# A change to a kernel

A Trainium2 kernel in raw Bass. Each change is traced through the code before it is run; then its result is given, and at the end why.

## The inputs

From the reference program:

~~~python
D_MODEL = 1024
BATCH = 1
SEQ = 512
DEPTH = 1
DEC_BATCH = 8
DEC_SEQ = 1
PAST_LEN = 2048
PAGE_SIZE = 128
HEAD_DIM = 64
N_HEADS = D_MODEL // HEAD_DIM
N_KV = 4
HPG = N_HEADS // N_KV
CMP_STRIDE = 16
CMP_BLOCK = 2 * CMP_STRIDE
CMP_HIDDEN = HEAD_DIM
SEL_BLOCK = 64
N_SELECT = 16
WINDOW = 512
Q_BLOCK = 128
S5_WIDTH = D_MODEL // 2
S5_CH = 16
S5_GROUPS = S5_WIDTH // S5_CH
S5_STATE = 64
D_FF = 4 * D_MODEL
D_Q = N_HEADS * HEAD_DIM
D_KV = N_KV * HEAD_DIM
D_IN = D_Q + 6 * D_KV + 3 * N_HEADS + S5_WIDTH + 2 * D_MODEL
SPLITS = [D_Q, D_Q + 6 * D_KV, D_Q + 6 * D_KV + 3 * N_HEADS, D_Q + 6 * D_KV + 3 * N_HEADS + S5_WIDTH]
EPS = 1e-6
NEG = -1e30
FORCE = 1e4
WIN_CACHE = min(WINDOW, PAST_LEN)
N_PAGES = PAST_LEN // PAGE_SIZE
N_PHYS = DEC_BATCH * N_PAGES + max(1, (DEC_BATCH * N_PAGES) // 4)
kernel_name = 'nsa_s5_gated_hybrid_step'
~~~

The reference program's inputs, by name, type and shape:

~~~text
x_prompt: float32 [1, 512, 1024]
x_sample: float32 [8, 1, 1024]
cache_kv_cmp: float32 [160, 128, 2, 4, 64]
cache_kv_slc: float32 [160, 128, 2, 4, 64]
state_kv_win: float32 [8, 512, 2, 4, 64]
state_s5: float32 [8, 32, 64, 2]
page_table: int32 [8, 16]
norm_mix_pre: float32 [1024]
norm_mix_post: float32 [1024]
norm_mlp_pre: float32 [1024]
norm_mlp_post: float32 [1024]
w_in: float32 [1024, 5168]
cmp_pe_k: float32 [32, 64]
cmp_w1_k: float32 [32, 64, 64]
cmp_w2_k: float32 [64, 64]
cmp_pe_v: float32 [32, 64]
cmp_w1_v: float32 [32, 64, 64]
cmp_w2_v: float32 [64, 64]
s5_a_re: float32 [32, 64]
s5_a_im: float32 [32, 64]
s5_log_dt: float32 [32]
s5_b_re: float32 [32, 64, 16]
s5_b_im: float32 [32, 64, 16]
s5_c_re: float32 [32, 16, 64]
s5_c_im: float32 [32, 16, 64]
s5_d: float32 [512]
s5_w_glu: float32 [512, 512]
s5_b_glu: float32 [512]
w_branch_nsa: float32 [1024, 1024]
w_branch_s5: float32 [512, 1024]
w_out: float32 [1024, 1024]
w_mlp_up: float32 [1024, 4096]
w_mlp_down: float32 [4096, 1024]
~~~

## The kernel

This version passes the check below. Parts that the changes do not touch are left out, as marked.

~~~python
from contextlib import ExitStack
import numpy as np
import concourse.bass as bass
from concourse import mybir
ALU = mybir.AluOpType
ACT = mybir.ActivationFunctionType
AX = mybir.AxisListType.X
F32 = mybir.dt.float32
BF16 = mybir.dt.bfloat16
I32 = mybir.dt.int32
P = 128
D = 1024
KD = D // P
T = 512
TT = T // P
NB = 8
NT = T + NB
HALF = NT // 2
PAGE = 128
N_PAGES = 16
N_PHYS = 160
NG, HPG, DH = 4, 4, 64
NH = NG * HPG
KVW = 2 * NG * DH
STRIDE = 16
NCH = N_PAGES * PAGE // STRIDE
NC = NCH - 1
NCP = T // STRIDE - 1
SELB = 64
NSEL = 33
TOPK = 16
WIN = 512
G5, N5, C5 = 32, 64, 16
NST = G5 // 2
FF = 4096
KF = FF // P
EPS = 1e-6
NEG = -1e30
FORCE = 1e4
C_KV = 1024
C_GN = C_KV + 3 * KVW
C_U = C_GN + 3 * NH
C_GM = C_U + 512
TWO_PI = 2.0 * np.pi
RND = 12582912.0
SLOT = 4096
NS = 3
CO_ID = 0
CO_MASK = CO_ID + P
CO_CMASK = CO_MASK + P
CO_ROWV = CO_CMASK + TT * NCP
CO_HSUM = CO_ROWV + TT
CO_HSUMT = CO_HSUM + 32
CO_BM = CO_HSUMT + P
CO_BMT = CO_BM + NB
CO_HM = CO_BMT + P
CO_ROW = CO_HM + NH
CO_GM16 = CO_ROW + 2
CO_N = CO_GM16 + 4 * NB
# ... lines 60 to 98 left out
PLAN = stream_plan()
SLAB = {(k, a): n for n, (k, a, _, _) in enumerate(PLAN)}
def landed_counts(who):
    counts, total = [], [0] * NS
    for n, entry in enumerate(PLAN):
        total[n % NS] += 16 * entry[2 + who]
        counts.append(total[n % NS])
    return counts
LANDED = [landed_counts(0), landed_counts(1)]
def projection_units():
# ... lines 109 to 114 left out
    for c in range(3):
        for m in range(4):
            rest.append(("gemm", ("win", (C_KV + KVW * c, 512)), m, P, ("kv", c, m)))
            if prev is not None:
                rest.append(("tr", *prev))
# ... lines 120 to 126 left out
HEAD_UNITS, REST_UNITS = projection_units()
N_UNITS_A = len(HEAD_UNITS) + len(REST_UNITS)
KV_TILES = [(c, m) for c in range(3) for m in range(4)]
def build(nc, a):
    with ExitStack() as ctx:
        def sb(name, shape, dt=F32):
            return ctx.enter_context(nc.sbuf_tensor(name, shape, dt))
        def sem(name):
            return ctx.enter_context(nc.semaphore(name))
# ... lines 136 to 143 left out
        QO = sb("QO", [P, 2 * KD * NT])
        KVU = sb("KVU", [P, 12 * NT])
        kvs = sb("kvs", [NB, 3 * KVW])
        R = sb("R", [P, 16896])
# ... lines 148 to 156 left out
        def tiny(n):
            used[0] += n
            assert used[0] <= 1600
            return small[:, used[0] - n:used[0]]
# ... lines 161 to 174 left out
        gsTs = tiny(NB)
        pos = tiny(1)
        gd = tiny(3)
        dmx, dsm, dinv = tiny(3), tiny(3), tiny(3)
        amx, asm, ainv = tiny(4), tiny(4), tiny(4)
        cmx, csm = tiny(NH), tiny(NH)
        PS = ctx.enter_context(nc.psum_tensor("PS", [P, 8, 512], F32))
# ... lines 182 to 185 left out
        perm_ready = sem("perm_ready")
# ... lines 187 to 213 left out
        y_full = sem("y_full")
        y_free = sem("y_free")
        st_full = sem("st_full")
        st_ready = sem("st_ready")
        kv_store = [sem(f"kv_store{i}") for i in range(4)]
        stores = sem("stores")
        copies = sem("copies")
        w1_in = sem("w1_in")
        pos_full = sem("pos_full")
        xt_full = sem("xt_full")
        xt_ready = sem("xt_ready")
# ... lines 225 to 270 left out
        ot_full = sem("ot_full")
        s5_store = sem("s5_store")
        BBT = R[:, 0:4096].rearrange("p (r i c) -> p r i c", r=2, i=NST)
        CCT = R[:, 4096:8192].rearrange("p (r i c) -> p r i c", r=2, i=NST)
        BBP = R[:, 8192:12288].rearrange("p (r i c) -> p r i c", r=2, i=NST)
        CCP = R[:, 12288:16384].rearrange("p (r i c) -> p r i c", r=2, i=NST)
        TAB = R[:, 8192:16384].rearrange("p (s r i t) -> p s r i t", s=2, r=2, i=4)
        WK = R[:, 16384:16896]
        STO = R[0:9, 8192:12288].rearrange("p (i c r) -> p i c r", i=NST, r=2)
# ... lines 280 to 289 left out
        XT = R[:, 0:1536].rearrange("p (s c) -> p s c", s=3)
        w1c = R[:, 1536:3584].rearrange("p (k s h) -> p k s h", k=2, s=8)
        SH = R[:, 3584:4096]
        PRE = R[:, 4096:4608]
        GEL = R[:, 4608:5120]
        w2 = R[:, 5120:5184]
        peT = R[:, 5184:5216].rearrange("p (k s) -> p k s", k=2)
        kcT = R[:, 5216:7520].rearrange("p (b q n) -> p b q n", b=9, q=2)
        vc = R[:, 7520:9824].rearrange("p (b c) -> p b c", b=9)
        ROWSP = R[:, 9824:9824 + 6144].rearrange("p (w g s d) -> p w g s d", w=3, g=4, s=8)
        QP = R[:, 9824:11872].rearrange("p (q b c) -> p q b c", q=2, b=NB)
        SA = R[:, 11872:13921]
        SW = R[:, 13921:14434]
        SC = R[:, 14434:14563]
        IMP = R[0:32, 14564:14697]
        SSEL = R[0:32, 14700:14733]
        SELX = R[:, 14740:14773]
        GH = R[:, 14780:14828]
        CMPA = R[0:32, 14828:15917].rearrange("p (j i) -> p j i", j=NSEL)
        CMPB = R[0:32, 1536:2625].rearrange("p (j i) -> p j i", j=NSEL)
        TIE = R[0:32, 2625:3714].rearrange("p (j i) -> p j i", j=NSEL)
        PTA = R[:, 1536:4096].rearrange("p (g c) -> p g c", c=P)
        PTN = R[0:NB, 4096:4352].rearrange("p (r c) -> p r c", r=2)
        PTC = R[:, 4352:4480]
        PNB = R[:, 4480:4496].rearrange("p (r b) -> p r b", r=2)
        OD = R[0:NH, 9824:11872].rearrange("p (x d) -> p x d", d=DH)
        OE = R[0:NH, 11872:13920].rearrange("p (x d) -> p x d", d=DH)
        OS = R[0:NH, 16160:16672].rearrange("p (b d) -> p b d", d=DH)
        KCZ = R[:, 16672:16796].rearrange("p (q j n) -> p q j n", q=2, j=2)
        KZ = R[:, 0:4096].rearrange("p (j k t) -> p j k t", j=2, k=4)
        PP = R[:, 9824:11872].rearrange("p (s r c) -> p s r c", s=2, r=2)
        PTP = R[:, 11872:13920].rearrange("p (s g c) -> p s g c", s=2, g=8)
        PTPC = R[:, 13920:14176].rearrange("p (s c) -> p s c", s=2)
        PCP = R[:, 14176:14176 + TT * NH * NCP].rearrange("p (t h n) -> p t h n", t=TT, h=NH)
# ... lines 324 to 333 left out
        def slab(n):
            return stream[:, n % NS, :]
        def slab_page(kind, arg, x):
            if kind == "kpage":
                return (4 * arg[1] + x // 4) * N_PAGES + 4 * arg[0] + x % 4
            return arg[0] * N_PAGES + x
        def wait_slab(eng, n):
            if PLAN[n][2]:
                eng.wait_ge(slab_in[n % NS], LANDED[0][n])
            if PLAN[n][3]:
                eng.wait_ge(rows_in[n % NS], LANDED[1][n])
        def pair(u):
            return PS[:, 2 * (u % 2):2 * (u % 2) + 2, :]
        def halves(ap):
            return ap.rearrange("p (h t) -> p h t", h=2)
        UA = N_UNITS_A
        U_GLU = UA
        U_MIX = U_GLU + 4
        U_OUT = U_MIX + 4 * KD
        U_UP = U_OUT + 2 * KD
        U_DOWN = U_UP + KF
        RS = [(b, half, kind, s4) for b in range(NB + 1) for half in range(2) for kind in range(2) for s4 in range(4)]
        KR = [(q, b, p) for q in range(5) for b in range(NB) for p in range(2)]
        N_RS = len(RS)
        TASKS = [(t, p, h, j) for t in range(TT) for p in range(2) for h in range(HPG) for j in range(2)]
        NTK = len(TASKS)
        OUT_ORDER = [("g", 0)]
# ... lines 361 to 365 left out
        def _(sp):
# ... lines 367 to 372 left out
            for n, (kind, arg, count, _) in enumerate(PLAN):
# ... lines 374 to 377 left out
                S = slab(n)
# ... lines 379 to 394 left out
                elif kind == "winrows":
                    kv, bh = arg
                    dst = S.rearrange("p (b g c) -> p b g c", b=4, g=4)
                    for b4 in range(4):
                        src = a["state_kv_win"][4 * bh + b4].rearrange("(g t) k x d -> t k g (x d)", t=P)[:, kv]
                        sp.dma_start(dst[:, b4], src).then_inc(done, 16)
                elif kind in ("kpage", "vpage"):
                    kv = int(kind == "vpage")
                    dst = S.rearrange("p (x c) -> p x c", x=16)
                    for x in range(0, 16, 2):
                        at = slab_page(kind, arg, x)
                        v = sp.value_load(pages[0:1, at:at + 1], min_val=0, max_val=N_PHYS - 1)
                        sp.dma_start(dst[:, x, :], slc[bass.DynSlice(v, 1)].rearrange("o t c -> (o t) c")
                                     [:, 256 * kv:256 * kv + 256]).then_inc(done, 16)
                elif kind == "glu":
                    sp.dma_start(S[:, 0:2048].rearrange("p (k c) -> p k c", k=4),
# ... lines 411 to 418 left out
                        for j in range(2):
                            sp.dma_start(dst[64 * j:64 * j + 64, 2, 4 * q:4 * q + 4, :],
                                         wn[q, j][:, :, c0:c0 + P]).then_inc(done, 16)
                    sp.dma_start(S[:, 3 * D:3 * D + 512].rearrange("p (k c) -> p k c", c=P),
                                 a["w_branch_s5"].rearrange("(k p) c -> p k c", p=P)[:, :, c0:c0 + P]
                                 ).then_inc(done, 16)
                elif kind == "out":
                    sp.dma_start(S.rearrange("p (k c) -> p k c", c=512),
                                 a["w_out"].rearrange("(k p) c -> p k c", p=P)[:, :, 512 * arg[0]:512 * arg[0] + 512]
                                 ).then_inc(done, 16)
                elif kind == "up":
                    sp.dma_start(S.rearrange("p (k c) -> p k c", c=512),
                                 a["w_mlp_up"].rearrange("(k p) c -> p k c", p=P)[:, :, 512 * arg[0]:512 * arg[0] + 512]
                                 ).then_inc(done, 16)
                elif kind == "down":
                    sp.dma_start(S.rearrange("p (k c) -> p k c", c=P),
                                 a["w_mlp_down"].rearrange("(k p) c -> p k c", p=P)[:, :, P * arg[0]:P * arg[0] + P]
                                 ).then_inc(done, 16)
        ROWS = [P] * TT + [NB]
        N_PAR = 14
        NORM_UNITS = [(t, half) for t in range(5) for half in range(2)]
        @block.gpsimd
        def _(pool):
            n_ch = [0]
            def link(ins):
                n_ch[0] += 1
                ins.then_inc(pool_ch, 1)
                pool.wait_ge(pool_ch, n_ch[0])
            pool.dma_start(a["kv_win_sample"][:, 0:WIN - 1].rearrange("b t k g d -> b (t k g d)"),
                           a["state_kv_win"][:, 1:WIN].rearrange("b t k g d -> b (t k g d)")).then_inc(copies, 16)
            nc.gpsimd.memset(R[:, 8192:12288], 0.0).then_inc(zero_ready, 1)
            nc.gpsimd.memset(R[:, 12288:16384], 0.0).then_inc(zero_ready, 1)
            pool.wait_ge(unit_ready, 1)
            pool.wait_ge(pair_free, 20)
            for grp in range(4):
                if grp >= 2:
                    pool.wait_ge(h_ready, 4 * (grp - 1))
                tr, ti = TAB[:, grp % 2, 0], TAB[:, grp % 2, 1]
                c = slice(4 * grp, 4 * grp + 4)
                nc.gpsimd.memset(tr[:, :, 0:1], 1.0)
                nc.gpsimd.memset(ti[:, :, 0:1], 0.0)
                nc.gpsimd.tensor_copy(ur[:, c], cs[:, c])
                link(nc.gpsimd.tensor_copy(ui[:, c], sn[:, c]))
                m = 1
                while m < T:
                    w = min(m, P)
                    for o in range(0, m, w):
                        Ur, Ui = (x[:, c].unsqueeze(2).to_broadcast([P, 4, w]) for x in (ur, ui))
                        Ar, Ai = (x[:, :, o:o + w] for x in (tr, ti))
                        Br, Bi = (x[:, :, m + o:m + o + w] for x in (tr, ti))
                        wk = WK[:, 0:4 * w].rearrange("p (i t) -> p i t", i=4)
                        nc.gpsimd.tensor_tensor(Br, Ar, Ur, ALU.mult)
                        link(nc.gpsimd.tensor_tensor(wk, Ai, Ui, ALU.mult))
                        link(nc.gpsimd.tensor_tensor(Br, Br, wk, ALU.subtract))
                        nc.gpsimd.tensor_tensor(Bi, Ar, Ui, ALU.mult)
                        link(nc.gpsimd.tensor_tensor(wk, Ai, Ur, ALU.mult))
                        link(nc.gpsimd.tensor_tensor(Bi, Bi, wk, ALU.add))
                    m *= 2
                    if m < T:
                        nc.gpsimd.tensor_tensor(tp0[:, c], ui[:, c], ui[:, c], ALU.mult)
                        link(nc.gpsimd.tensor_tensor(tp1[:, c], ur[:, c], ui[:, c], ALU.mult))
                        link(nc.gpsimd.tensor_tensor(ur[:, c], ur[:, c], ur[:, c], ALU.mult))
                        link(nc.gpsimd.tensor_tensor(ur[:, c], ur[:, c], tp0[:, c], ALU.subtract))
                        link(nc.gpsimd.tensor_tensor(ui[:, c], tp1[:, c], tp1[:, c], ALU.add))
                nc.gpsimd.tensor_copy(tp0[:, 0:1], ur[:, 0:1]).then_inc(table_ready, 1)
            pool.wait_ge(rows_ready, 1)
            cmp_rows = a["cache_kv_cmp"].rearrange("n (c s) k g d -> (n c) (s k g d)", s=8)
            slc_rows = a["cache_kv_slc"].rearrange("n t k g d -> (n t k) (g d)")
            for n, (kind, arg, _, count) in enumerate(PLAN):
                if count == 0:
                    continue
                pool.wait_ge(slab_used, n - NS + 1)
                if kind == "cmp":
                    b, half = arg
                    pool.indirect_dma_start(slab(n), None, cmp_rows, bass.IndirectOffsetOnAxis(
                        ap=row_cmp[:, half, b:b + 1], axis=0)).then_inc(rows_in[n % NS], 16)
                    continue
                kv = int(kind == "vpage")
                dst = slab(n).rearrange("p (x c) -> p x c", x=16)
                for x in range(1, 16, 2):
                    at = slab_page(kind, arg, x)
                    pool.indirect_dma_start(dst[:, x, :], None, slc_rows, bass.IndirectOffsetOnAxis(
                        ap=row_kv[:, kv, at:at + 1], axis=0)).then_inc(rows_in[n % NS], 16)
            pool.wait_ge(od_full, 1)
            nc.gpsimd.memset(KZ[64:128, 0, :, :], 0.0)
            nc.gpsimd.memset(KZ[0:64, 1, :, :], 0.0).then_inc(kz_ready, 1)
            for n, (t, p, h, j) in enumerate(TASKS):
                head = (2 * p + j) * HPG + h
                pool.wait_ge(as_rec, n + 1)
                for r in range(2):
                    k = 2 * (n % 2) + r
                    ins = nc.gpsimd.tensor_scalar(PP[:, n % 2, r, 0:P * (t + 1)], PP[:, n % 2, r, 0:P * (t + 1)],
                                                  ainv[:, k:k + 1], gtm[:, t, 3 * head + 1 + r:3 * head + 2 + r],
                                                  ALU.mult, ALU.mult)
                ins.then_inc(as_p, 1)
            pool.wait_ge(copies, 16)
        @block.scalar
        def _(act):
            n_ch = [0]
            def link(ins):
                n_ch[0] += 1
                ins.then_inc(act_ch, 1)
                act.wait_ge(act_ch, n_ch[0])
            def par(dst, src):
                act.dma_start(dst, src, allow_slow_non_contiguous=True).then_inc(par_in, 16)
            act.dma_start(pages[:, :], a["page_table"].rearrange("b (o n) -> o (b n)", o=1).to_broadcast(
                [P, NB * N_PAGES])).then_inc(pages_in, 16)
            for g in range(N_PAGES):
                act.dma_start(pages8[8 * g:8 * g + 8, :], a["page_table"].rearrange("b (o n) -> n o b", o=1)[g]
                              .to_broadcast([8, NB]), allow_slow_non_contiguous=True).then_inc(pages_in, 16)
            for w, name in enumerate(("norm_mix_pre", "norm_mlp_pre")):
                par(gT[:, w, :], a[name].rearrange("(k p) -> p k", p=P))
            for dst, name in ((are, "s5_a_re"), (aim, "s5_a_im")):
                for g in range(2):
                    par(dst[64 * g:64 * g + 64, :], a[name].rearrange("(i g) n -> g n i", g=2)[g])
            for g in range(2):
                par(ldt[64 * g:64 * g + 64, :],
                    a["s5_log_dt"].rearrange("(o i g) -> g o i", g=2, o=1)[g].to_broadcast([64, NST]))
            for r, name in enumerate(("s5_b_re", "s5_b_im")):
                for g in range(2):
                    par(bld[64 * g:64 * g + 64, r, :, :], a[name].rearrange("(i g) n c -> g n i c", g=2)[g])
            par(s5d[:, :], a["s5_d"].rearrange("(k p) -> p k", p=P))
            par(bglu[:, :], a["s5_b_glu"].rearrange("(k p) -> p k", p=P))
            act.dma_start(QO[0:NB, KD * NT:KD * NT + 4096],
                          a["state_s5"].rearrange("b g n r -> b (g n r)")).then_inc(h0_in, 16)
            def rms(src, junk_):
                for t, r in enumerate(ROWS):
                    link(nc.scalar.activation(junk_[0:r, :], src[0:r, t, :], ACT.Square,
                                              accum_out=ssq[0:r, t:t + 1]))
                nc.scalar.activation(ssq[:, 0:TT], ssq[:, 0:TT], ACT.Sqrt, scale=1.0 / D,
                                     bias=epsb[:, :])
                nc.scalar.activation(ssq[0:NB, TT:5], ssq[0:NB, TT:5], ACT.Sqrt, scale=1.0 / D,
                                     bias=epsb[0:NB, :]).then_inc(root_ready, 1)
# ... lines 552 to 560 left out
            act.wait_ge(zero_ready, 2)
            for r, name in enumerate(("s5_c_re", "s5_c_im")):
                for ii in range(4):
                    for g in range(2):
# ... lines 565 to 568 left out
            nkv = 0
            for u, unit in enumerate(HEAD_UNITS + REST_UNITS):
                act.wait_ge(pair_full, u + 1)
                kind = unit[0]
# ... lines 573 to 595 left out
                    if nkv >= 4:
                        act.wait_ge(kv_store[nkv % 4], 16 * (nkv // 4))
                    if c > 0 and m >= 2:
                        dst = vtm[:, :, 256 * (c - 1) + P * (m - 2):256 * (c - 1) + P * (m - 1)]
                    else:
                        dst = kst[:, nkv % 4]
                    nc.scalar.activation(kvs[:, KVW * c + P * m:KVW * c + P * m + P], pr[0:NB, 1, 0:P], ACT.Copy)
                    nc.scalar.activation(dst, pr[:, 0, :].rearrange("p (t c) -> p t c", t=TT),
                                         ACT.Copy).then_inc(pair_free, 1)
                    act.wait_ge(pair_free, u + 1)
                    name = ("kv_cmp_prompt", "kv_slc_prompt", "kv_win_prompt")[c]
                    out = a[name].rearrange("o (t p) k g d -> p (o t) (k g d)", p=P)[:, :, P * m:P * m + P]
                    act.dma_start(out, dst).then_inc(kv_store[nkv % 4], 16)
                    nkv += 1
                    continue
                elif kind == "trg":
                    nc.scalar.activation(gs8[0:NB, :], pr[0:NB, 1, 0:3 * NH], ACT.Copy)
                    ins = nc.scalar.activation(gtm[:, :, :],
                                               pr[:, 0, 0:TT * 3 * NH].rearrange("p (t c) -> p t c", t=TT), ACT.Copy)
                elif kind in ("bb", "cc"):
                    _, ri, q = unit
                    ins = nc.scalar.activation((BBT if kind == "bb" else CCT)[:, ri, 4 * q:4 * q + 4, :],
                                               pr[:, 0, :].rearrange("p (i c) -> p i c", i=4), ACT.Copy,
                                               scale=-1.0 if kind == "cc" and ri else 1.0)
                else:
                    ins = nc.scalar.activation(h0T if kind == "h0" else buS,
                                               pr[:, 0, 0:256].rearrange("p (i r b) -> p i r b", i=NST, r=2), ACT.Copy)
                ins.then_inc(pair_free, 1)
            for v in range(8):
                act.wait_ge(st_full, v + 1)
                src = PS[0:9, v % 2, :].rearrange("p (i r c) -> p i r c", i=2, r=2)
                for r in range(2):
                    ins = nc.scalar.activation(STO[:, 2 * v:2 * v + 2, :, r], src[:, :, r, :], ACT.Copy)
                ins.then_inc(st_ready, 1)
            act.wait_ge(st_ready, 8)
            flat = R[0:9, 8192:12288]
            act.dma_start(a["s5_prompt"].rearrange("b g n r -> b (g n r)"), flat[0:1]).then_inc(s5_store, 16)
            act.dma_start(a["s5_sample"].rearrange("b g n r -> b (g n r)"), flat[1:9]).then_inc(s5_store, 16)
            for c, name in enumerate(("kv_cmp_sample", "kv_slc_sample")):
                act.dma_start(a[name].rearrange("b o k g d -> (b o) (k g d)"),
                              kvs[:, KVW * c:KVW * c + KVW]).then_inc(stores, 16)
            act.dma_start(a["kv_win_sample"].rearrange("b t k g d -> b t (k g d)")[:, WIN - 1, :],
                          kvs[:, 2 * KVW:3 * KVW]).then_inc(stores, 16)
            act.wait_ge(s5_store, 32)
            act.wait_ge(y_free, 4)
            for k, kv in enumerate("kv"):
                w1 = a[f"cmp_w1_{kv}"].rearrange("(f s e) d h -> f e d s h", f=2, e=2)
                for f in range(2):
                    col = 64 * (f ^ k)
                    for e in range(2):
                        act.dma_start(w1c[64 * e:64 * e + 64, k, :, col:col + 64], w1[f, e]).then_inc(w1_in, 16)
                act.dma_start(w2[64 * k:64 * k + 64, :], a[f"cmp_w2_{kv}"]).then_inc(w1_in, 16)
                for e in range(2):
                    act.dma_start(peT[64 * e:64 * e + 64, k, :],
                                  a[f"cmp_pe_{kv}"].rearrange("(s e) d -> e d s", e=2)[e],
                                  allow_slow_non_contiguous=True).then_inc(w1_in, 16)
            def xt_evac(r, w):
                act.wait_ge(xt_full, r + 1)
                if r >= 3:
                    act.wait_ge(xt_used, r - 2)
                bank = 4 + r % 3 if r < N_RS else 6 + (r - N_RS) % 2
                nc.scalar.activation(XT[:, r % 3, 0:w], PS[:, bank, 0:w], ACT.Copy).then_inc(xt_ready, 1)
            def gelu(b):
                w = 4 * (NC if b < NB else NCP)
                act.wait_ge(pre_ready, b + 1)
                if b:
                    act.wait_ge(l2_full, b)
                nc.scalar.activation(GEL[:, 0:w], PRE[:, 0:w], ACT.Gelu_apprx_tanh).then_inc(gelu_ready, 1)
            for r, (b, half, kind, s4) in enumerate(RS):
                xt_evac(r, 4 * (NCH if b < NB else NCP + 1))
                if b and r % 16 == 3:
                    gelu(b - 1)
            gelu(NB)
            act.wait_ge(l2_full, NB + 1)
            act.dma_start(R[0:32, 2625:3714], a["tie"].rearrange("p j i -> p (j i)")).then_inc(tie_in, 16)
            for r in range(len(KR)):
                xt_evac(N_RS + r, 512)
                if r == 15:
                    act.wait_ge(sc_max, 1)
                    nc.scalar.activation(SC[:, 0:NC], SC[:, 0:NC], ACT.Exp, bias=dmx[:, 0:1],
                                         accum_out=dsm[:, 0:1]).then_inc(sc_exp, 1)
            act.wait_ge(smax, 1)
            nc.scalar.activation(SA, SA, ACT.Exp, bias=dmx[:, 1:2], accum_out=dsm[:, 1:2])
            nc.scalar.activation(SW[:, 1:513], SW[:, 1:513], ACT.Exp, bias=dmx[:, 2:3],
# ... lines 680 to 742 left out
            def out_units(base, stage):
                for i, (kind, m) in enumerate(OUT_ORDER):
                    u = base + i
                    act.wait_ge(pair_full, u + 1)
# ... lines 747 to 775 left out
        def _(dve):
            n_ch = [0]
            def link(ins):
                n_ch[0] += 1
                ins.then_inc(dve_ch, 1)
                dve.wait_ge(dve_ch, n_ch[0])
            V = nc.vector
# ... lines 783 to 786 left out
            def pre_norm(first, src, dst, gains, which):
# ... lines 788 to 790 left out
                def evac(t):
                    for half in range(2):
                        v = first + 2 * t + half
                        w = ROWS[t]
                        dve.wait_ge(xnt_full, v + 1)
                        V.tensor_tensor(hT[:, 4 * half:4 * half + 4, P * t:P * t + w],
                                        PS[:, 4 + v % 4, 0:4 * w].rearrange("p (k c) -> p k c", k=4),
                                        gains[:, 4 * half:4 * half + 4].unsqueeze(2).to_broadcast([P, 4, w]),
                                        ALU.mult).then_inc(xnt_free, 1)
                for t, r in enumerate(ROWS):
                    if t >= 2:
                        dve.wait_ge(xnt_full, first + 2 * (t - 1))
# ... lines 803 to 842 left out
            CR, CI = (x.unsqueeze(2).to_broadcast([P, NST, C5]) for x in (cor, coi))
# ... lines 844 to 848 left out
            for r, op in ((0, ALU.subtract), (1, ALU.add)):
                for ii in range(4):
                    for g in range(2):
                        rows, col = slice(64 * g, 64 * g + 64), 32 * ii + 16 * g
                        ins = V.tensor_tensor(BBP[rows, r, ii:NST:4, col:col + C5], bwk[rows, 2 * r, ii:NST:4, :],
                                              bwk[rows, 2 * r + 1, ii:NST:4, :], op)
            ins.then_inc(bb_ready, 1)
            def y_evac(q):
                dve.wait_ge(y_full, q + 1)
                V.scalar_tensor_tensor(uT[:, q, 0:T], uT[:, q, 0:T], s5d[:, q:q + 1], PS[:, 6, 0:T],
                                       ALU.mult, ALU.add)
                V.scalar_tensor_tensor(uT[:, q, T:NT], uT[:, q, T:NT], s5d[:, q:q + 1], PS[:, 7, 0:NB],
                                       ALU.mult, ALU.add).then_inc(y_free, 1)
            t1, t2, xr, xi = (w[:, 0:T] for w in W5[0:4])
            for i in range(NST):
# ... lines 864 to 872 left out
                link(V.tensor_tensor(t2, bi, st, ALU.mult))
                V.tensor_tensor(xr, t1, t2, ALU.add)
                link(V.tensor_tensor(xi, bi, ct, ALU.mult))
                V.tensor_tensor(t2, br, st, ALU.mult).then_inc(bu_free, 1)
                dve.wait_ge(bu_free, i + 1)
                r = mag[:, i:i + 1].to_broadcast([P, T])
                link(V.tensor_tensor(xi, xi, t2, ALU.subtract))
                V.tensor_tensor_scan(xr, r, xr, 0.0, ALU.mult, ALU.add)
                link(V.tensor_tensor_scan(xi, r, xi, 0.0, ALU.mult, ALU.add))
                if i >= 2:
                    dve.wait_ge(h_used, i - 1)
                V.tensor_tensor(hr[:, 0:T], ct, xr, ALU.mult)
                link(V.tensor_tensor(t2, st, xi, ALU.mult))
                V.tensor_tensor(hr[:, 0:T], hr[:, 0:T], t2, ALU.subtract)
                V.tensor_tensor(hi[:, 0:T], st, xr, ALU.mult)
                link(V.tensor_tensor(t1, ct, xi, ALU.mult))
                V.tensor_tensor(hi[:, 0:T], hi[:, 0:T], t1, ALU.add)
                V.scalar_tensor_tensor(sst[:, 0], h0T[:, i, 0], abr[:, i:i + 1], buS[:, i, 0], ALU.mult, ALU.add)
                link(V.scalar_tensor_tensor(sst[:, 1], h0T[:, i, 1], abr[:, i:i + 1], buS[:, i, 1],
                                            ALU.mult, ALU.add))
                V.scalar_tensor_tensor(hr[:, T:NT], h0T[:, i, 1], nabi[:, i:i + 1], sst[:, 0], ALU.mult, ALU.add)
                link(V.scalar_tensor_tensor(hi[:, T:NT], h0T[:, i, 0], abi[:, i:i + 1], sst[:, 1],
                                            ALU.mult, ALU.add))
                V.tensor_copy(hS[:, i, 0], hr[:, T - 1:NT])
                V.tensor_copy(hS[:, i, 1], hi[:, T - 1:NT]).then_inc(h_ready, 1)
                if i % 4 == 0 and i:
                    y_evac(i // 4 - 1)
            y_evac(3)
            dve.wait_ge(pos_full, 1)
            V.tensor_copy(pos[0:64], PS[0:64, 7, 0:1])
            link(V.tensor_copy(pos[64:128], PS[0:64, 7, 1:2]))
            def permute(w):
                b, half, kind = w // 4, w // 2 % 2, w % 2
                n = NCH if b < NB else NCP + 1
                s = SLAB[("cmp", (b, half))]
                if kind == 0:
                    wait_slab(dve, s)
                if w >= 3:
                    dve.wait_ge(xt_full, 4 * (w - 2))
                V.tensor_copy(ROWSP[0:n, w % 3], slab(s)[0:n].rearrange("p (s k g d) -> p k g s d", s=8, k=2, g=4)
                              [:, kind]).then_inc(perm_ready, 1)
            for w in range(4):
                permute(w)
            for b in range(NB + 1):
                if b < NB:
                    permute(4 * b + 4)
                    permute(4 * b + 5)
                n = NCH if b < NB else NCP + 1
                k4 = PS[:, 2 * (b % 2), 0:4 * n].rearrange("p (g n) -> p g n", g=4)
                v4 = PS[:, 2 * (b % 2) + 1, 0:4 * n].rearrange("p (g n) -> p g n", g=4)
                sh4 = SH[:, 0:4 * n].rearrange("p (g n) -> p g n", g=4)
                pr4 = PRE[:, 0:4 * (n - 1)].rearrange("p (g n) -> p g n", g=4)
                dve.wait_ge(acc_full, b + 1)
                V.tensor_copy(SH[0:64, 0:4 * n], PS[64:128, 2 * (b % 2), 0:4 * n])
                link(V.tensor_copy(SH[64:128, 0:4 * n], PS[0:64, 2 * (b % 2) + 1, 0:4 * n]))
                if b:
                    dve.wait_ge(gelu_ready, b)
                for rows, acc in ((slice(0, 64), k4), (slice(64, 128), v4)):
                    ins = V.scalar_tensor_tensor(pr4[rows], acc[rows][:, :, 0:n - 1], pos[rows, 0:1],
                                                 sh4[rows][:, :, 1:n], ALU.add, ALU.add)
                ins.then_inc(pre_ready, 1)
                if b < NB:
                    permute(4 * b + 6)
                dve.wait_ge(l2_full, b + 1)
                for j in range(2):
                    V.tensor_copy(kcT[64 * j:64 * j + 64, b, :, 0:n - 1],
                                  PS[0:64, 2 * (b % 2), 0:4 * (n - 1)].rearrange("p (q j n) -> p q j n", q=2, j=2)
                                  [:, :, j, :])
                if b == NB:
                    link(V.memset(KCZ, 0.0))
                    for j in range(2):
# ... lines 944 to 947 left out
                if b < NB:
                    permute(4 * b + 7)
                else:
                    link(V.memset(QP[:, :, :, :], 0.0))
# ... lines 952 to 964 left out
            V.tensor_reduce(gd, GH.rearrange("p (h r) -> p r h", r=3), AX, ALU.add)
            V.reduce_max(dmx[:, 0:1], SC[:, 0:NC], AX, negate=True).then_inc(sc_max, 1)
            dve.wait_ge(sc_exp, 1)
            link(V.reciprocal(dinv[:, 0:1], dsm[:, 0:1]))
# ... lines 969 to 995 left out
            link(V.tensor_copy(SW[:, 0:512], PS[:, 4, :]))
            V.reduce_max(dmx[:, 2:3], SW[:, 1:513], AX, negate=True)
            V.reduce_max(dmx[:, 1:2], SA, AX, negate=True).then_inc(smax, 1)
            dve.wait_ge(sexp, 1)
            link(V.reciprocal(dinv[:, 1:3], dsm[:, 1:3]))
# ... lines 1001 to 1041 left out
            for n in range(NTK + 2):
                if n < NTK:
                    t = TASKS[n][0]
                    dve.wait_ge(as_full, n + 1)
                    for r in range(2):
                        k = 2 * (n % 2) + r
                        ins = V.reduce_max(amx[:, k:k + 1], PS[:, 1 + k, 0:P * (t + 1)], AX, negate=True)
                    ins.then_inc(as_max, 1)
                if 1 <= n <= NTK:
# ... lines 1051 to 1070 left out
            for m in range(KD):
                dve.wait_ge(pair_free, U_MIX + 4 * m + 4)
                A, B, N_, S_ = (mxb[:, m % 2, w, :] for w in range(4))
# ... lines 1074 to 1076 left out
            def post_norm(which, roots):
                dve.wait_ge(root_ready, roots + 1)
                dve.wait_ge(gain_in, 16 * (which + 1))
                V.reciprocal(rstd[:, 0:TT], ssq[:, 0:TT])
                link(V.reciprocal(rstd[0:NB, TT:5], ssq[0:NB, TT:5]))
                for t, r in enumerate(ROWS):
                    link(V.scalar_tensor_tensor(ytm[0:r, t, :], ytm[0:r, t, :], rstd[0:r, t:t + 1], gain[0:r, :],
                                                ALU.mult, ALU.mult))
                    V.tensor_tensor(x1[0:r, t, :], x1[0:r, t, :], ytm[0:r, t, :], ALU.add).then_inc(x1_ready, 1)
# ... lines 1086 to 1093 left out
        def _(pe):
            M = nc.tensor.matmul
            def tp(out, in_, rows=P):
                return nc.tensor.transpose(out, in_, ident[0:rows, 0:rows])
            def norm_transposes(first, src):
                for v0, (t, half) in enumerate(NORM_UNITS):
                    v = first + v0
                    r = ROWS[t]
                    pe.wait_ge(xn_ready, first // 2 + t + 1)
                    if v >= 4:
                        pe.wait_ge(xnt_free, v - 3)
                    for k in range(4):
                        ins = tp(PS[:, 4 + v % 4, r * k:r * k + r],
                                 src[0:r, t % 2, P * (4 * half + k):P * (4 * half + k) + P], r)
                    ins.then_inc(xnt_full, 1)
            def open_pair(u):
                if u >= 2:
                    pe.wait_ge(pair_free, u - 1)
            def gemm(u, lhs, rhs, w=P):
                n = len(lhs)
                for hf in range(2):
                    for k in range(n):
                        ins = M(pair(u)[0:w, hf, 0:HALF], lhs[k], rhs[k][:, HALF * hf:HALF * hf + HALF],
                                start=(k == 0), stop=(k == n - 1))
                return ins
            def back(u, src, w=P):
                for t in range(TT):
                    tp(pair(u)[:, 0, w * t:w * t + w], src[0:w, P * t:P * t + P], w)
                return tp(pair(u)[0:NB, 1, 0:w], src[0:w, T:NT], w)
# ... lines 1123 to 1125 left out
            last_of = {}
            for u, unit in enumerate(HEAD_UNITS + REST_UNITS):
                if unit[0] == "gemm":
                    last_of[SLAB[unit[1]]] = u
            def projection(u, unit):
# ... lines 1131 to 1133 left out
                if kind == "gemm":
# ... lines 1135 to 1138 left out
                    S = slab(n)[:, 0:KD * width].rearrange("p (k c) -> p k c", c=width)
# ... lines 1140 to 1168 left out
                else:
                    pe.wait_ge(pair_free, u - 1)
                    for i in range(NST):
                        for r in range(2):
                            ins = M(pr[:, 0, 16 * i + 8 * r:16 * i + 8 * r + 8], BBT[:, r, i, :],
                                    uT[:, i // 4, T:NT], start=True, stop=True)
                ins.then_inc(pair_full, 1)
            def s5_slot(i):
                if i < NST:
                    if i >= 1:
                        pe.wait_ge(bu_free, i)
                    M(PS[:, 4, :], BBT[:, 0, i, :], uT[:, i // 4, 0:T], start=True, stop=True)
                    M(PS[:, 5, :], BBT[:, 1, i, :], uT[:, i // 4, 0:T], start=True, stop=True).then_inc(bu_full, 1)
                if i >= 1:
                    i -= 1
                    q, ii = i // 4, i % 4
                    pe.wait_ge(h_ready, i + 1)
                    if ii == 0 and q:
                        pe.wait_ge(y_free, q)
                    for r in range(2):
                        h = W5[4 + 2 * (i % 2) + r]
# ... lines 1190 to 1193 left out
                    if e:
                        pe.wait_ge(h_used, i + 1)
                        pe.sem_inc(y_full, 1)
            for u, unit in enumerate(HEAD_UNITS):
                projection(u, unit)
            pe.wait_ge(pair_free, len(HEAD_UNITS))
            slot = 0
            for i, unit in enumerate(REST_UNITS):
                projection(len(HEAD_UNITS) + i, unit)
                if i % 2 == 1 and slot <= NST:
# ... lines 1204 to 1209 left out
            for v in range(8):
# ... lines 1211 to 1216 left out
                ins.then_inc(st_full, 1)
            pe.wait_ge(w1_in, 16 * 14)
            for k in range(2):
                for s in range(16):
                    f = s // 8
                    ins = M(PS[0:64, 7, k:k + 1], w1c[:, k, s % 8, 64 * (f ^ k):64 * (f ^ k) + 64], peT[:, k, s:s + 1],
                            start=(s == 0), stop=(s == 15))
            ins.then_inc(pos_full, 1)
            def xpose(r):
                b, half, kind, s4 = RS[r]
# ... lines 1227 to 1238 left out
            def layer1(r):
                b, half, kind, s4 = RS[r]
                n = 4 * (NCH if b < NB else NCP + 1)
                pe.wait_ge(xt_ready, r + 1)
                if b >= 2 and r % 16 == 0:
                    pe.wait_ge(l2_ready, b - 1)
                ins = M(PS[:, 2 * (b % 2) + kind, 0:n], w1c[:, kind, 4 * half + s4, :], XT[:, r % 3, 0:n],
                        start=(half == 0 and s4 == 0), stop=(half == 1 and s4 == 3))
                ins.then_inc(xt_used, 1)
                if r % 16 == 15:
                    pe.wait_ge(xt_used, r + 1)
                    pe.sem_inc(acc_full, 1)
            def layer2(b):
                n = NC if b < NB else NCP
                pe.wait_ge(gelu_ready, b + 1)
                M(PS[0:64, 2 * (b % 2), 0:4 * n], w2[0:64, :], GEL[0:64, 0:4 * n], start=True, stop=True)
                for g in range(4):
                    ins = M(PS[0:n, 2 * (b % 2) + 1, 64 * g:64 * g + 64], GEL[64:128, n * g:n * g + n], w2[64:128, :],
                            start=True, stop=True)
                ins.then_inc(l2_full, 1)
            pe.wait_ge(pos_full, 1)
            for r in range(N_RS + 1):
                if r < N_RS:
# ... lines 1262 to 1269 left out
            BP = [(b, p) for b in range(NB) for p in range(2)]
            for c0, w, rhs in ((0, NC, lambda b, p: kcT[:, b, p, 0:NC]),
                               (NC, 1, lambda b, p: kT[:, p, T + b:T + b + 1]),
                               (NC + 1, 1, lambda b, p: kT[:, 2 + p, T + b:T + b + 1])):
                for i, (b, p) in enumerate(BP):
                    M(PS[:, 5, c0:c0 + w], QP[:, p, b, :], rhs(b, p), start=(i == 0), stop=(i == 15))
            M(PS[:, 4, 0:3 * NH], consts[0:NB, CO_BMT:CO_BMT + P], gs8[0:NB, :], start=True,
              stop=True).then_inc(sc_full, 1)
            def key_t(r):
                q, b, p = KR[r]
# ... lines 1280 to 1282 left out
                S = slab(n).rearrange("p (b g c) -> p b g c", b=4, g=4)
# ... lines 1284 to 1290 left out
            def key_s(r):
                q, b, p = KR[r]
                pe.wait_ge(xt_ready, N_RS + r + 1)
                if r == 64:
                    pe.wait_ge(sc_max, 1)
                ins = M(PS[:, q, :], QP[:, p, b, :], XT[:, (N_RS + r) % 3, :],
                        start=(b == 0 and p == 0), stop=(b == NB - 1 and p == 1))
                ins.then_inc(xt_used, 1)
                if r % 16 == 15:
                    pe.wait_ge(xt_used, N_RS + r + 1)
                    pe.sem_inc(s_full, 1)
            for r in range(len(KR) + 1):
# ... lines 1303 to 1306 left out
                if r == 32:
                    pe.wait_ge(pc_ready, 1)
                    M(PS[0:32, 5, 0:NC], consts[:, CO_HSUM:CO_HSUM + 32], SC[:, 0:NC], start=True,
                      stop=True).then_inc(imp_full, 1)
                if r == 56:
                    pe.wait_ge(sel_ready, 1)
                    M(PS[:, 5, 0:NSEL], consts[0:32, CO_HSUMT:CO_HSUMT + P], SSEL, start=True,
                      stop=True).then_inc(selx_full, 1)
            pe.wait_ge(p_ready, 1)
            for v in range(6):
# ... lines 1317 to 1328 left out
            def out_bank(r, b):
                return PS[0:NH, 4 * r + b // 2, 256 * (b % 2):256 * (b % 2) + 256]
            def new_token(r, b):
                c0 = KVW * (1 + r) + 256
                M(out_bank(r, b), PTN[:, r, NH * b:NH * b + NH], kvs[:, c0:c0 + 256], start=True, stop=False)
            for b in range(NB):
                n = SLAB[("winrows", (1, b // 4))]
                if b % 4 == 0:
                    wait_slab(pe, n)
                S = slab(n).rearrange("p (b g c) -> p b g c", b=4, g=4)
# ... lines 1339 to 1344 left out
            for b in range(NB):
# ... lines 1346 to 1349 left out
                S = slab(n).rearrange("p (x c) -> p x c", x=16)
# ... lines 1351 to 1356 left out
            for t in range(TT):
                for p in range(2):
                    for h in range(HPG):
                        c = 2 * NCP * (HPG * p + h)
                        ins = M(PS[:, t, c:c + 2 * NCP], qT[:, 4 * p + h, P * t:P * t + P],
                                KCZ[:, p].rearrange("p j n -> p (j n)"), start=True, stop=True)
                ins.then_inc(cs_full, 1)
            pe.wait_ge(ot_ready, 1)
# ... lines 1365 to 1369 left out
            def scores(n):
                t, p, h, j = TASKS[n]
                if n >= 2:
                    pe.wait_ge(as_exp, n - 1)
                for r in range(2):
                    bank = 1 + 2 * (n % 2) + r
                    M(PS[:, bank, 0:P * (t + 1)], qT[:, 4 * p + h, P * t:P * t + P],
                      KZ[:, j, 2 * r + p, 0:P * (t + 1)], start=True, stop=False)
                    ins = M(PS[:, bank, P * t:P * t + P], idb[:, :], maskb[:, :], start=False, stop=True)
                ins.then_inc(as_full, 1)
            def probs(n):
                t, p, h, j = TASKS[n]
                pe.wait_ge(as_p, n + 1)
                if n >= 1:
                    pe.wait_ge(at_a, n)
                    pe.wait_ge(at_d, n)
                for r in range(2):
                    for k in range(t + 1):
                        tp(PS[:, 5 + r, P * k:P * k + P], PP[:, n % 2, r, P * k:P * k + P])
                tp(PS[0:NCP, 0, 0:P], PCP[:, t, (2 * p + j) * HPG + h, :]).then_inc(at_full, 1)
            def values(n):
# ... lines 1391 to 1401 left out
                M(PS[0:64, 7, 0:P], vc[0:NCP, NB, 64 * g:64 * g + 64], PTPC[0:NCP, n % 2, :],
                  start=False, stop=True).then_inc(ao_full, 1)
            for n in range(NTK + 2):
                if n < NTK:
# ... lines 1406 to 1414 left out
            S = slab(n)[:, 0:2048].rearrange("p (k c) -> p k c", k=4)
# ... lines 1416 to 1421 left out
            for m in range(KD):
                n = SLAB[("mix", (m,))]
                wait_slab(pe, n)
                S = slab(n)[:, 0:3 * D].rearrange("p (w k c) -> p w k c", w=3, c=P)
# ... lines 1426 to 1438 left out
            def out_units(base, key, kt, per, src, stage):
                for i, (kind, m) in enumerate(OUT_ORDER):
                    u = base + i
                    open_pair(u)
                    if kind == "g":
                        n = SLAB[(key, (m // per,))]
                        wait_slab(pe, n)
                        S = slab(n).rearrange("p (k c) -> p k c", k=kt)
# ... lines 1447 to 1458 left out
            for m in range(KF):
# ... lines 1460 to 1463 left out
                S = slab(n).rearrange("p (k c) -> p k c", k=KD)
# ... lines 1465 to 1472 left out
INPUTS = ["x_prompt", "x_sample", "cache_kv_cmp", "cache_kv_slc", "state_kv_win", "state_s5", "page_table",
# ... lines 1474 to 1477 left out
KVS = (2, NG, DH)
OUTPUTS = [("y_prompt", (1, T, D)), ("y_sample", (NB, 1, D)),
           ("kv_cmp_prompt", (1, T) + KVS), ("kv_slc_prompt", (1, T) + KVS), ("kv_win_prompt", (1, WIN) + KVS),
           ("s5_prompt", (1, G5, N5, 2)),
           ("kv_cmp_sample", (NB, 1) + KVS), ("kv_slc_sample", (NB, 1) + KVS), ("kv_win_sample", (NB, WIN) + KVS),
           ("s5_sample", (NB, G5, N5, 2))]
def kernel(**inputs):
# ... lines 1485 to 1491 left out
    for name, v in given.items():
        arrays[f"in_{name}"] = v
        aps[name] = nc.dram_tensor(f"in_{name}", v.shape, mybir.dt.from_np(v.dtype), kind="ExternalInput").ap()
    for name, shape in OUTPUTS:
        aps[name] = nc.dram_tensor(f"out_{name}", shape, F32, kind="ExternalOutput").ap()
# ... lines 1497 to 1500 left out
~~~

## The check

Each version is built for the chip and then run in the instruction-level simulator with its race detector on. The run must end, and the outputs must be finite and agree with the reference within bounds. A version can fail by a data race, a semaphore race, a deadlock, NaN or inf, wrong values, a read of memory that it has not written, or a refusal by the build. The simulator fills memory that was never written with NaN and refuses most reads of bytes that still belong to an earlier tile.

## Change 1, to the kernel above

~~~diff
--- before.py
+++ after.py
@@ -444,8 +444,6 @@
                 n_ch[0] += 1
                 ins.then_inc(pool_ch, 1)
                 pool.wait_ge(pool_ch, n_ch[0])
-            pool.dma_start(a["kv_win_sample"][:, 0:WIN - 1].rearrange("b t k g d -> b (t k g d)"),
-                           a["state_kv_win"][:, 1:WIN].rearrange("b t k g d -> b (t k g d)")).then_inc(copies, 16)
             nc.gpsimd.memset(R[:, 8192:12288], 0.0).then_inc(zero_ready, 1)
             nc.gpsimd.memset(R[:, 12288:16384], 0.0).then_inc(zero_ready, 1)
             pool.wait_ge(unit_ready, 1)
@@ -481,6 +479,9 @@
                         link(nc.gpsimd.tensor_tensor(ur[:, c], ur[:, c], tp0[:, c], ALU.subtract))
                         link(nc.gpsimd.tensor_tensor(ui[:, c], tp1[:, c], tp1[:, c], ALU.add))
                 nc.gpsimd.tensor_copy(tp0[:, 0:1], ur[:, 0:1]).then_inc(table_ready, 1)
+                bs = slice(2 * grp, 2 * grp + 2)
+                pool.dma_start(a["kv_win_sample"][bs, 0:WIN - 1].rearrange("b t k g d -> b (t k g d)"),
+                               a["state_kv_win"][bs, 1:WIN].rearrange("b t k g d -> b (t k g d)")).then_inc(copies, 16)
             pool.wait_ge(rows_ready, 1)
             cmp_rows = a["cache_kv_cmp"].rearrange("n (c s) k g d -> (n c) (s k g d)", s=8)
             slc_rows = a["cache_kv_slc"].rearrange("n t k g d -> (n t k) (g d)")
@@ -511,7 +512,7 @@
                                                   ainv[:, k:k + 1], gtm[:, t, 3 * head + 1 + r:3 * head + 2 + r],
                                                   ALU.mult, ALU.mult)
                 ins.then_inc(as_p, 1)
-            pool.wait_ge(copies, 16)
+            pool.wait_ge(copies, 16 * 4)
         @block.scalar
         def _(act):
             n_ch = [0]
@@ -621,6 +622,18 @@
                     ins = nc.scalar.activation(h0T if kind == "h0" else buS,
                                                pr[:, 0, 0:256].rearrange("p (i r b) -> p i r b", i=NST, r=2), ACT.Copy)
                 ins.then_inc(pair_free, 1)
+            act.wait_ge(y_free, 4)
+            for k, kv in enumerate("kv"):
+                w1 = a[f"cmp_w1_{kv}"].rearrange("(f s e) d h -> f e d s h", f=2, e=2)
+                for f in range(2):
+                    col = 64 * (f ^ k)
+                    for e in range(2):
+                        act.dma_start(w1c[64 * e:64 * e + 64, k, :, col:col + 64], w1[f, e]).then_inc(w1_in, 16)
+                act.dma_start(w2[64 * k:64 * k + 64, :], a[f"cmp_w2_{kv}"]).then_inc(w1_in, 16)
+                for e in range(2):
+                    act.dma_start(peT[64 * e:64 * e + 64, k, :],
+                                  a[f"cmp_pe_{kv}"].rearrange("(s e) d -> e d s", e=2)[e],
+                                  allow_slow_non_contiguous=True).then_inc(w1_in, 16)
             for v in range(8):
                 act.wait_ge(st_full, v + 1)
                 src = PS[0:9, v % 2, :].rearrange("p (i r c) -> p i r c", i=2, r=2)
@@ -637,18 +650,6 @@
             act.dma_start(a["kv_win_sample"].rearrange("b t k g d -> b t (k g d)")[:, WIN - 1, :],
                           kvs[:, 2 * KVW:3 * KVW]).then_inc(stores, 16)
             act.wait_ge(s5_store, 32)
-            act.wait_ge(y_free, 4)
-            for k, kv in enumerate("kv"):
-                w1 = a[f"cmp_w1_{kv}"].rearrange("(f s e) d h -> f e d s h", f=2, e=2)
-                for f in range(2):
-                    col = 64 * (f ^ k)
-                    for e in range(2):
-                        act.dma_start(w1c[64 * e:64 * e + 64, k, :, col:col + 64], w1[f, e]).then_inc(w1_in, 16)
-                act.dma_start(w2[64 * k:64 * k + 64, :], a[f"cmp_w2_{kv}"]).then_inc(w1_in, 16)
-                for e in range(2):
-                    act.dma_start(peT[64 * e:64 * e + 64, k, :],
-                                  a[f"cmp_pe_{kv}"].rearrange("(s e) d -> e d s", e=2)[e],
-                                  allow_slow_non_contiguous=True).then_inc(w1_in, 16)
             def xt_evac(r, w):
                 act.wait_ge(xt_full, r + 1)
                 if r >= 3:
~~~

### Trace

1. The diff, in order.
 - Pool hunk 1 removes the single DRAM-to-DRAM copy into `kv_win_sample` (`copies`, +16) from the head of the pool stream.
 - Pool hunk 2 adds, in each `grp`, a copy of batches `2*grp:2*grp+2`, +16 on `copies`, after `table_ready`.
 - Pool hunk 3 changes the final wait to `copies` >= 64.
 - Scalar hunk 4 inserts `act.wait_ge(y_free, 4)` and the w1/w2/pe loads before the STO evacuation loop. They write `w1c` (R 1536:3584), `w2` (R 5120:5184) and `peT` (R 5184:5216), and increment `w1_in`.
 - Scalar hunk 5 removes the same block from its place after `act.wait_ge(s5_store, 32)`.

2. The pool copies. `grp` 0 gives batches 0:2, `grp` 1 gives 2:4, `grp` 3 gives 6:8, so all NB = 8 are covered once. Rows are 0:511 of the destination and 1:512 of the source, each row 511*512 elements long as before. The scalar engine stores row `WIN - 1` = 511, which is disjoint. No name `bs` is used elsewhere in the pool block. DRAM to DRAM is legal from this queue.

3. Does the count on `copies` still mean completion? Four copies give 4*16 = 64, and the only printed wait asks for exactly 64, the full total. A full count over all transfers cannot be reached by a partial mix. This closes at `pool.wait_ge(copies, 16 * 4)`.

4. Do the early loads overwrite live BBT or CCT? BBT is R 0:4096 and CCT is R 4096:8192, so `w1c` lies in BBT, and `w2` and `peT` lie in CCT. `y_free` reaches 4 in `y_evac(3)`, after `y_full` 4. The PE raises `y_full` only after `pe.wait_ge(h_used, i + 1)`, with i = 15 at the last. The CCT matmuls themselves are partly left out in `s5_slot`. The BBT matmul for i = 15 precedes `bu_full`, on which the scan's result depends. The `buS` unit reads BBT too, but the scalar unit loop has waited `pair_full` for every unit. That overlap closes at `act.wait_ge(y_free, 4)`.

5. Can the moved wait deadlock? `y_evac(3)` needs only the S5 slots, and the PE issues those before its `for v in range(8)` loop. No STO work is needed for it, so it ends. `w1_in` receives 2*(4+1+2) = 14 loads, and the PE waits for 16*14. It balances.

6. What went with the old position? Formerly the w1 loads were issued after `st_ready` 8 and `act.wait_ge(s5_store, 32)`. Thus `w1_in` = 224 implied that both S5 stores had finished reading STO. The chain onward is: PE `pe.wait_ge(w1_in, 16 * 14)`, then `ins.then_inc(pos_full, 1)`, then the vector engine's `dve.wait_ge(pos_full, 1)`, two `pos` copies, and `permute(0)`.

7. What does `permute` write? `ROWSP` is R 9824:15968, with 2048 columns per slot. `permute(0)` writes R 9824:11872 on n = 128 partitions, and `permute(1)` writes 11872:13920. `STO` is R[0:9, 8192:12288]. Both slots overlap it on partitions 0 to 8. Evacuation v covers 512 columns from 8192 + 512*v: v = 3 reaches 10240, v = 6 is 11264:11776, v = 7 is 11776:12288.

8. Does another wait protect STO? `permute(0)` waits only through `wait_slab(dve, s)`, the arrival of the cmp slab; the wait on `xt_full` starts at w = 3. The PE loop `for v in range(8)` is partly left out and may wait on earlier `st_ready` values. It cannot wait for `s5_store` before its last `st_full`: the stores are issued after `act.wait_ge(st_ready, 8)`, which needs `st_full` 8. After the loop, the printed PE lines go from `w1_in` straight to `pos_full`. The vector lines from `y_evac(3)` to `permute` are all printed and name neither `st_ready` nor `s5_store`. The only printed wait on `s5_store` is on the scalar queue, now behind nothing that gates `w1_in`.

9. Consequence: the store DMAs `flat[0:1]` and `flat[1:9]` read R 8192:12288 while `permute(0)` and `permute(1)` may write R 9824 onward. The scalar evacuation of v = 7 is not ordered against them either. The Trainium skill's DMA page says the usable order for a DMA is its completion semaphore, and none reaches the vector engine here.

10. Other effects. PSUM bank 7 for `pos` still follows `y_free` 4 through `w1_in`. Layer 1 on banks 0 and 1 needs `xt_ready`, which comes on the scalar queue after `s5_store`, so the `st` banks are read first. `XT` is likewise written after that wait.

11. The pool split and the BBT/CCT overlap hold. The missing order between the S5 stores' reads of STO and the vector writes to ROWSP exists on every schedule, whatever the timing, so the race detector should report it. Stale or mixed `s5_prompt`/`s5_sample` values would be only a possible later symptom. The forecast is a data race.

Verdict before the run: it fails with a data race (chance of passing: 4 in 100).

### Result

The version failed with a data race.

~~~text
RaceCondition: Single-core race (core 0)
WRITE(R) without proper synchronization with prior op READ(R) that updates s5_store to 16, but this WRITE only waited on s5_store >= 0. The prior op is SDMA packets on HWDGE queue of Activation (qActDynamicHW) engines 0 (#74 on engine 0).
Prior Instruction I-3810 : ACT DMACopy wait:S[st_ready]>=8 out=[dt.float32@out_s5_prompt_set:[[4096, 1], [1, 4096]]] in=[dt.float32@R_set+8192:[[16896, 1], [1, 4096]]] queue=qActDynamicHW mode=Copy oob_is_err=True cce_op=AluOpType.bypass single_packet=False ant_dge_precooked=True  update:S[s5_store]+=16
Current Instruction I-5903 : DVE TensorCopy wait:S[rows_in1]>=16 out=[dt.float32@R_set+9824:[[16896, 128], [1, 2048]]] in=[dt.float32@stream_set+4096:[[12288, 128], [64, 4], [512, 8], [1, 64]]]  update:S[perm_ready]++1
~~~

## Trying a fix

Steps 8 and 9 found this: I-5903 is `permute(0)` writing R+9824, I-3810 the `flat[0:1]` store reading R+8192, with `s5_store` never awaited by the vector engine. It must wait for both stores, 32, before the first `permute`; waiting there leaves the early loads in place.

~~~diff
--- before.py
+++ after.py
@@ -913,4 +913,5 @@
                 V.tensor_copy(ROWSP[0:n, w % 3], slab(s)[0:n].rearrange("p (s k g d) -> p k g s d", s=8, k=2, g=4)
                               [:, kind]).then_inc(perm_ready, 1)
+            dve.wait_ge(s5_store, 32)
             for w in range(4):
                 permute(w)
~~~

The count of 32 is the whole total of both stores, and they follow `st_ready` 8, so the wait orders all STO writes and reads before every ROWSP write. No deadlock is visible: the stores need the `st_full` loop, whose inputs precede `y_evac(3)`. The remaining risk is an alias in left-out lines that the early `w1c`, `w2` and `peT` loads overwrite, or another order that rested on `w1_in`; neither shows in the printed code. Chance of passing: 88 in 100.

The patched version passed the check.

The pass confirms that `dve.wait_ge(s5_store, 32)` is enough in the simulator; the patched version was not run on a chip. It cures the fault: both stores' reads and every STO evacuation now precede `permute(0)`. It gives up overlap of the permutes with those stores, but keeps the early loads and the split copies, neither tested alone. That the `st_full` loop's inputs precede `y_evac(3)` was partly a guess at left-out lines.

## Why change 1 failed

A buffer that a DMA reads may be overwritten by an engine only once that DMA is known to be complete; its full completion count shows this, and the writing engine may wait for it itself or be ordered behind it through other engines' waits; the rule comes from the message and from the Trainium skill's DMA page. Before the change, the scalar queue's own `s5_store` wait, carried on by `w1_in` and `pos_full`, gave this order. A chip could be harmed too: the vector engine may overwrite state not yet read, giving wrong `s5_prompt` or `s5_sample` (not run).

The trace in hindsight. The forecast was right. Steps 6 to 8 decided it, and they hold. Step 4 rested partly on the left-out `s5_slot` lines, and step 5 on unprinted slot lines for the claim that the S5 slots precede the PE's `for v in range(8)` loop; step 8 bounded that loop's left-out waits by the `st_ready` 8 dependence. The result settles one store against `permute(0)`. It does not name the second fault of step 9, the scalar evacuation of v = 7 against the vector writes. The patched version does not have it, since the stores behind `s5_store` 32 are issued after `act.wait_ge(st_ready, 8)`.

To carry over. When a block of DMA loads moves ahead of a wait on its queue, follow the loads' semaphore to each engine that waits on it, and check whether a later write into an aliased buffer relied on the wait left behind.
